# A change to a kernel

A Trainium2 kernel in Tile for eight cores. Each change is traced through the code before it is run; then its result is given, and at the end why.

## The inputs

From the reference program:

~~~python
D_MODEL = 1024
BATCH = 1
SEQ = 512
DEPTH = 1
CHUNK = 64
Q_BLOCK = 128
EPS = 1e-6
D_MIX = D_MODEL
SB_WIDTH = D_MIX // 2
SB_HEADS = 8
SB_HEAD_DIM = SB_WIDTH // SB_HEADS
GLA_WIDTH = D_MIX - SB_WIDTH
GLA_HEADS = 4
GLA_DV = GLA_WIDTH // GLA_HEADS
GLA_DK = GLA_DV // 2
GLA_KEY_WIDTH = GLA_HEADS * GLA_DK
GLA_GATE_RANK = 16
GLA_GATE_TAU = 16.0
IN_SIZES = (SB_WIDTH, SB_WIDTH, SB_WIDTH,
            GLA_KEY_WIDTH, GLA_KEY_WIDTH, GLA_WIDTH,
            GLA_GATE_RANK,
            GLA_WIDTH)
D_IN_PROJ = SB_WIDTH * 3 + GLA_KEY_WIDTH * 2 + GLA_WIDTH + GLA_GATE_RANK + GLA_WIDTH
PEER_HEADS = 8
PEER_N_KEYS = 128
PEER_N_EXPERTS = PEER_N_KEYS * PEER_N_KEYS
PEER_QUERY_DIM = 256
PEER_HALF = PEER_QUERY_DIM // 2
PEER_TOPK = 16
PEER_TOKEN_BLOCK = 128
kernel_name = "hybrid_sb_gla_peer_adaln_block"
_drawn_inputs = setup_float32
def setup_float32(seed: int = 0) -> dict:
    key = jax.random.key(0)
    ks = jax.random.split(key, 16)
    d = D_MODEL
    nrm = jax.random.normal
    return {
        "x": nrm(ks[0], (BATCH, SEQ, d), jnp.float32),
        "c": nrm(ks[1], (BATCH, d), jnp.float32),
        "w_ada": nrm(ks[2], (DEPTH, d, 6 * d), jnp.float32) * (0.5 * d ** -0.5),
        "b_ada": nrm(ks[3], (DEPTH, 6 * d), jnp.float32) * 0.05,
        "w_in": nrm(ks[4], (DEPTH, d, D_IN_PROJ), jnp.float32) * d ** -0.5,
        "w_gla_gate_up": nrm(ks[5], (DEPTH, GLA_GATE_RANK, GLA_KEY_WIDTH), jnp.float32) * GLA_GATE_RANK ** -0.5,
        "b_gla_gate": nrm(ks[6], (DEPTH, GLA_KEY_WIDTH), jnp.float32) * 0.1,
        "g_sb_norm": 1.0 + 0.02 * nrm(ks[7], (DEPTH, SB_WIDTH), jnp.float32),
        "g_gla_norm": 1.0 + 0.02 * nrm(ks[8], (DEPTH, GLA_WIDTH), jnp.float32),
        "w_out": nrm(ks[9], (DEPTH, D_MIX, d), jnp.float32) * D_MIX ** -0.5,
        "w_peer_q": nrm(ks[10], (DEPTH, d, PEER_HEADS * PEER_QUERY_DIM), jnp.float32) * d ** -0.5,
        "peer_keys_a": nrm(ks[11], (DEPTH, PEER_HEADS, PEER_N_KEYS, PEER_HALF), jnp.float32) * PEER_HALF ** -0.5,
        "peer_keys_b": nrm(ks[12], (DEPTH, PEER_HEADS, PEER_N_KEYS, PEER_HALF), jnp.float32) * PEER_HALF ** -0.5,
        "peer_u": nrm(ks[13], (DEPTH, PEER_N_EXPERTS, d), jnp.float32) * d ** -0.5,
        "peer_v": nrm(ks[14], (DEPTH, PEER_N_EXPERTS, d), jnp.float32) * PEER_HEADS ** -0.5,
        "g_final": 1.0 + 0.02 * nrm(ks[15], (d,), jnp.float32),
    }
def setup_float32(seed=0):
    import zlib
    import numpy as np
    out = dict(_drawn_inputs(seed))
    spreads = {}
    factors = {'b_gla_gate': 6.65,
     'g_sb_norm': 125.22,
     'g_gla_norm': 196.848,
     'g_final': 23.561,
     'w_peer_q': 8.0,
     'peer_keys_a': 8.0,
     'peer_keys_b': 8.0,
     'peer_u': 8.0,
     'peer_v': 8.0}
    for name, (base, spread) in spreads.items():
        noise = np.random.default_rng([zlib.crc32(name.encode()), seed]).standard_normal(out[name].shape)
        drawn = base * np.exp(spread * noise) if base else spread * noise
        out[name] = __import__('jax').numpy.asarray(drawn.astype(out[name].dtype))
    for name, factor in factors.items():
        out[name] = (out[name] * factor).astype(out[name].dtype)
    return out
def setup_inputs():
    return {k: jnp.asarray(v).astype(jnp.bfloat16) for k, v in setup_float32(0).items()}
~~~

## The kernel

This version passes the check below. Parts that the changes do not touch are left out, as marked.

~~~python
import math
import concourse.bass as bass
from concourse import mybir
from concourse.kernels.custom_comms.mesh import (
    tile_mesh_allgather_device,
    tile_mesh_alltoall_device,
)
AF = mybir.ActivationFunctionType
OP = mybir.AluOpType
AX = mybir.AxisListType
BF = mybir.dt.bfloat16
F16 = mybir.dt.float16
F32 = mybir.dt.float32
I32 = mybir.dt.int32
G = [list(range(8))]
ALL = ("core_a", "core_b", "hbm")
PAIR = ("core_a", "core_b")
EPS = 1e-6
T = 512
D = 1024
GROUPS = [(0, 1, 16), (1, 1, 8), (2, 2, 5), (4, 4, 3), (8, 8, 1)]
NCAND = 54
DUMP = None
# ... lines 24 to 38 left out
    def __init__(self, eng, link):
        self.eng, self.link, self.on, self.last = eng, link, False, None
    def __getattr__(self, name):
        f = getattr(self.eng, name)
        def call(*a, **k):
            inst = f(*a, **k)
            if hasattr(inst, "ins"):
                if self.on and self.last is not None:
                    self.link(inst, self.last)
                self.last = inst
            return inst
        return call
def kernel(tc, ins, outs):
    nc = tc.nc
    def dump(name, ap):
        if DUMP is not None:
            DUMP(tc, name, ap)
    def after(inst, ref):
        tc.add_manual_dep(inst.ins, ref.ins.name,
                          mybir.DependencyInfo(mybir.DependencyClass.NoSync, mybir.DependencyReason.DATA),
                          reason="order")
        return inst
    V, S, P, PE = InOrder(nc.vector, after), InOrder(nc.scalar, after), nc.gpsimd, InOrder(nc.tensor, after)
    def in_order(on, *engines):
        for e in engines:
            e.on = on
    with tc.sbuf_pool(name="keep", bufs=1) as keep, tc.psum_pool(name="ps", bufs=1) as psp:
        def bank(tag, dt=F32):
            n = 512 if dt == F32 else 1024
            return psp.tile([128, n], dt, tag=tag, name="b" + tag, bufs={"z": 2, "g": 1, "t": 1, "pa": 2, "pb": 2}[tag])
        S.preload_act_table_set("natural_log_exp_and_others")
        identf = keep.tile([128, 128], F32, name="identf")
        ident16 = keep.tile([128, 128], F16, name="ident16")
        identb = keep.tile([128, 128], BF, name="identb")
        onesb = keep.tile([128, 128], BF, name="onesb")
        epst = keep.tile([128, 1], F32, name="epst")
        iota_i = keep.tile([128, 128], I32, name="iota_i")
        UT = keep.tile([128, 8, 2048], BF, name="UT")
        wout = keep.tile([128, 8, D], BF, name="wout", tag="wo")
        wq = keep.tile([128, 8, 256], BF, name="wq")
        keysT = keep.tile([128, 2, 128], F16, name="keysT")
        h2own = keep.tile([128, 2, 8, 32], F16, name="h2own")
        x1T = keep.tile([128, 2, 8, 32], F32, name="x1T")
        H2 = [keep.tile([128, 8, 8, 32], F16, name=f"H2{i}") for i in range(2)]
        modf = keep.tile([128, 48], F32, name="modf")
        PV = keep.tile([128, 64], F32, name="PV")
        SO = keep.tile([128, 2, 8, 32], F16, name="SO")
        RO = keep.tile([128, 2, 8, 32], F16, name="RO")
# ... lines 87 to 96 left out
        def rsq(out, ssq, n, tmp):
            np_ = out.shape[0]
            S.activation(tmp, ssq, AF.Ln, bias=epst[0:np_], scale=1.0 / n)
            return S.activation(out, tmp, AF.Exp, scale=-0.5)
        def ut_block(j, us):
            for kk in range(2):
                b = bank("z", BF)
                for k4 in range(4):
                    for a2 in range(2):
                        k = kk * 4 + k4
                        PE.transpose(b[:, k4 * 256 + a2 * 128:k4 * 256 + (a2 + 1) * 128],
                                     us[j][:, a2, k * 128:(k + 1) * 128], identb[:])
                dst = UT[:, kk * 4:kk * 4 + 4, j * 256:(j + 1) * 256]
                src = b[:].rearrange("p (k e) -> p k e", k=4)
                if kk == 0:
                    S.copy(dst, src)
                else:
                    V.tensor_copy(dst, src)
        with tc.sbuf_pool(name="ph1", bufs=1) as p1:
            p0c = tc.sbuf_pool(name="ph0", bufs=1)
            p0 = p0c.__enter__()
            PR = p1.tile([64, 128], BF, name="PR")
            ccol = p1.tile([128, 1], BF, name="ccol")
            brow = p1.tile([1, 128], BF, name="brow")
            onerow = p1.tile([1, T], BF, name="onerow")
            xt = p0.tile([128, 4, D], BF, name="xt")
            wada = p0.tile([128, 2 * D], BF, name="wada")
            wada2 = keep.tile([128, 4 * D], BF, name="wada2", tag="a1")
            xown = p1.tile([64, D], BF, name="xown")
            WS = p1.tile([128, 8, 320], BF, name="WS")
            WGQK = p1.tile([128, 8, 128], BF, name="WGQK")
            wgr = p0.tile([128, 8, 64], BF, name="wgr")
            wlr = p0.tile([128, 8, 16], BF, name="wlr")
            WZG = p1.tile([128, 8, 128], F16, name="WZG")
            wup = p0.tile([16, 64], BF, name="wup")
            keys = p1.tile([128, 2, 128], BF, name="keys")
            chain = []
            def prefetch(dst, src, depth=2, hold=None):
                d = nc.sync.dma_start(out=dst, in_=src)
                if hold is not None:
                    tc.add_manual_dep(d.ins, hold.ins.name,
                                      mybir.DependencyInfo(mybir.DependencyClass.Sync,
                                                           mybir.DependencyReason.DATA),
                                      reason="keep the queue free")
                if len(chain) >= depth:
                    tc.add_manual_dep(d.ins, chain[-depth].ins.name,
                                      mybir.DependencyInfo(mybir.DependencyClass.Sync,
                                                           mybir.DependencyReason.DATA),
                                      reason="prefetch depth")
                chain.append(d)
            xr = ins["x"][0].rearrange("(i p) d -> p i d", p=128)
            wadar = ins["w_ada"][0]
            nc.sync.dma_start(out=ccol[:], in_=ins["c"].rearrange("a p -> p a"))
            nc.sync.dma_start(out=xt[:, 0], in_=xr[:, 0])
            nc.sync.dma_start(out=wada[:], in_=wadar[:, 0:2 * D])
# ... lines 152 to 155 left out
            V.memset(onerow[:], 1.0)
            P.dma_start(out=PR[0:48, :], in_=ins["b_ada"][0].rearrange("(k p) -> k p", p=128))
            P.dma_start(out=wup[:], in_=ins["w_gla_gate_up"][0])
            P.dma_start(out=PR[48:56, :], in_=ins["g_final"].rearrange("(k p) -> k p", p=128))
            P.dma_start(out=PR[56:57, 0:64], in_=ins["g_sb_norm"][:, :])
            P.dma_start(out=PR[57:58, 0:64], in_=ins["g_gla_norm"][:, :])
            P.dma_start(out=brow[:, 0:64], in_=ins["b_gla_gate"][:, :])
            pid = nc.sync.partition_id()
            g64 = (pid // 2) * 64
            oth = (pid // 2) * 128 + (1 - pid % 2) * 64
            wi = ins["w_in"][0].rearrange("(k p) c -> p k c", p=128)
            def win(dst, base, off, depth=4):
                n = dst.shape[-1]
                src = wi[:, :, base:base + n] if off is None else wi[:, :, bass.ds(off + base, n)]
                prefetch(dst, src, depth)
            win(wlr[:], 2560, None)
            win(wgr[:], 2576, pid * 64)
            win(WS[:, :, 0:64], 0, pid * 64, 2)
            win(WS[:, :, 64:128], 512, pid * 64, 2)
            win(WGQK[:, :, 0:64], 1536, g64)
            win(WGQK[:, :, 64:128], 1792, g64)
            win(WS[:, :, 128:192], 1024, pid * 64)
            win(WS[:, :, 192:256], 2048, pid * 64)
            win(WS[:, :, 256:320], 2048, oth)
            prefetch(wada2[:, 0:2 * D], wadar[:, 2 * D:4 * D], 4)
            prefetch(wada2[:, 2 * D:4 * D], wadar[:, 4 * D:6 * D], 4)
            for hf in range(2):
                prefetch(xown[hf * 32:hf * 32 + 32, :], ins["x"][0][bass.ds(pid * 32 + hf * 256, 32), :], 4)
            prefetch(keys[:, 0], ins["peer_keys_a"][0, 0], 4)
            prefetch(keys[:, 1], ins["peer_keys_b"][0, 0], 4)
            for c in range(2):
                prefetch(wout[0:64, 4 * c:4 * c + 4],
                         ins["w_out"][0][256 * c:256 * c + 256, :].rearrange("(r p) d -> p r d", p=64), 4)
                prefetch(wout[64:128, 4 * c:4 * c + 4],
                         ins["w_out"][0][512 + 256 * c:768 + 256 * c, :].rearrange("(r p) d -> p r d", p=64), 4)
            prefetch(wq[:], ins["w_peer_q"][0].rearrange("(k p) c -> p k c", p=128), 3)
            Ur = ins["peer_u"][0].rearrange("(a b) d -> b a d", b=128)
            Vr = ins["peer_v"][0].rearrange("(a b) d -> b a d", b=128)
            un = []
            for j in range(8):
                u = keep.tile([128, 2, D], BF, name=f"un{j}", tag=f"u{j}")
                prefetch(u[:], Ur[:, 2 * j:2 * j + 2], 2)
                un.append(u)
            trin = p1.tile([128, 128], F16, name="trin")
            nones = p1.tile([128, 128], F16, name="nones")
            negm = p1.tile([128, 128], F16, name="negm")
            m01 = p1.tile([128, 128], mybir.dt.int16, name="m01")
            d0 = p1.tile([64, 2, 128], F16, name="d0")
# ... lines 204 to 213 left out
            P.memset(d0[:, :, 0:1], 0.0)
            P.tensor_scalar(brow[:, 0:64], brow[:, 0:64], -1.0, None, OP.mult)
            cneg = p0.tile([128, 1], F32, name="cneg")
            csig = p0.tile([128, 1], F32, name="csig")
            cT = p1.tile([128, 1], F16, name="cT")
# ... lines 219 to 221 left out
            csl = S.activation(csig[:], csig[:], AF.Exp, scale=-1.0)
            cTi = V.tensor_tensor(cT[:], ccol[:], csig[:], OP.mult)
            mp = bank("t")
            mpart = p1.tile([128, 48], F32, name="mpart")
            mall1 = p0.tile([128, 8, 16], F32, name="mall1")
            mall2 = p1.tile([128, 8, 32], F32, name="mall2")
# ... lines 228 to 231 left out
            ssq = p1.tile([128, 4], F32, name="ssq")
            rx = p1.tile([128, 4], F32, name="rx")
            lx = p1.tile([128, 4], F32, name="lx")
            xn = p0.tile([128, 4, D], F16, name="xn")
            hT = [p1.tile([128, 8, 256], F16, name=f"hT{i}") for i in range(2)]
            for i in range(4):
                if i in (0, 1):
                    junk = p0.tile([128, D], BF, name="junk")
                    after(S.activation(junk[:], xt[:, i], AF.Square, accum_out=ssq[:, i:i + 1]), csl)
                else:
                    junk2 = p0.tile([128, D], BF, name="junk2")
# ... lines 243 to 248 left out
            def xpose(i):
                for k in range(8):
                    o = (k % 4) * 256 + (i % 2) * 128
                    t_ = PE.transpose(xT[(i // 2) * 2 + k // 4][:, o:o + 128], xn[:, i, k * 128:(k + 1) * 128], ident16[:])
                    if i:
                        after(t_, seq[-1])
                seq.append(t_)
            xpose(0)
            wlT = p0.tile([16, D], BF, name="wlT")
            b = bank("pa", BF)
            for k in range(8):
                t_ = after(PE.transpose(b[0:16, k * 128:(k + 1) * 128], wlr[:, k], identb[:]), seq[-1])
            seq.append(t_)
            S.copy(wlT[:], b[0:16, :])
            xpose(1)
            tp = bank("t", BF)
            t_ = after(PE.transpose(tp[:, 0:64], PR[:], identb[0:64, 0:64]), seq[-1])
            seq.append(t_)
            S.copy(PV[:], tp[:, 0:64])
            xpose(2)
            b = bank("pa")
            for k in range(8):
                t_ = after(PE.matmul(b[:, k * 64:(k + 1) * 64], wlT[:, k * 128:(k + 1) * 128], wup[:],
# ... lines 272 to 276 left out
            sc1 = p0.tile([128, 8], F32, name="sc1")
            sc2 = keep.tile([128, 8], F32, name="sc2")
            V.tensor_reduce(modf[:, 0:16], mall1[:].rearrange("p r q -> p q r"), AX.X, OP.add)
            V.tensor_tensor(modf[:, 0:16], modf[:, 0:16], PV[:, 0:16], OP.add)
            V.tensor_scalar(sc1[:], modf[:, 8:16], 1.0, None, OP.add)
            in_order(True, V, S, PE)
            def htile(hf):
                for k in range(8):
                    src = xT[hf * 2 + k // 4][:, (k % 4) * 256:(k % 4 + 1) * 256]
                    if k % 2 == 0:
                        S.activation(hT[hf][:, k], src, AF.Identity, bias=modf[:, k:k + 1], scale=sc1[:, k:k + 1])
                    else:
                        V.tensor_scalar(hT[hf][:, k], src, sc1[:, k:k + 1], modf[:, k:k + 1], OP.mult, OP.add)
            htile(0)
            htile(1)
# ... lines 292 to 294 left out
            az = pa.tile([64, T], F32, name="az")
            mz = pa.tile([64, T], F32, name="mz")
            bc = pa.tile([64, 4, 128], F32, name="bc")
            qT = pa.tile([64, T], F16, name="qT")
            kT = pa.tile([64, T], F16, name="kT")
            mq = pa.tile([64, 4], F32, name="mq")
            mk = pa.tile([64, 4], F32, name="mk")
            qg = pa.tile([64, 4, 128], F32, name="qg")
            kg = pa.tile([64, 4, 128], F32, name="kg")
            qb = pa.tile([64, 4, 128], BF, name="qb")
            kb = pa.tile([64, 4, 128], BF, name="kb")
            fe = pa.tile([64, 3], F32, name="fe")
            vs = pa.tile([128, 4, 64], F16, name="vs")
            vg = pa.tile([128, 4, 128], F16, name="vg")
            gr = pa.tile([64, T], F32, name="gr")
            ngr = pa.tile([64, T], F32, name="ngr")
            sq = pa.tile([64, T], BF, name="sq")
            lr_ = pa.tile([64, T], F32, name="lr_")
            kn = pa.tile([128, 3, 64], BF, name="kn")
            sc = pa.tile([128, 4, 128], F16, name="sc")
            kvs = pa.tile([64, 3, 128], F32, name="kvs")
            stb = pa.tile([64, 3, 128], BF, name="stb")
            sqg = pa.tile([128, T], BF, name="sqg")
            lg = pa.tile([64, T], F32, name="lg")
            og = pa.tile([64, T], F32, name="og")
            xoT = pa.tile([128, 8, 64], F32, name="xoT")
            x1s = pa.tile([128, 2, 8, 32], F32, name="x1s")
            sq2 = pa.tile([128, 2, 8, 32], BF, name="sq2")
            r2 = pa.tile([128, 2, 32], F32, name="r2")
            bzg = bank("g")
            def flat(t, hf):
                return t[:, 2 * hf:2 * hf + 2].rearrange("p c t -> p (c t)")
            def proj(out, wt, hf, bias=None):
                for k in range(8):
                    m = PE.matmul(out, wt[:, k], hT[hf][:, k], start=(k == 0), stop=(k == 7 and bias is None))
                if bias is not None:
                    m = PE.matmul(out, bias, onerow[:, 0:256], start=False, stop=True)
                return m
            def mod2():
                mp2 = bank("t")
                for q in range(32):
                    PE.matmul(mp2[:, q:q + 1], wada2[:, q * 128:(q + 1) * 128], cT[:], start=True, stop=True)
                V.tensor_copy(mpart[:, 16:48], mp2[:, 0:32])
                tile_mesh_allgather_device(tc, mall2[:], mpart[:, 16:48], "R p f -> S p R f", replica_groups=G)
                yield
                b = bank("t", BF)
                for k in range(8):
                    PE.transpose(b[:, k * 64:(k + 1) * 64], xown[:, k * 128:(k + 1) * 128], identb[0:64, 0:64])
                S.copy(xoT[:].rearrange("p k t -> p (k t)"), b[:, 0:512])
                yield
                V.tensor_reduce(modf[:, 16:48], mall2[:].rearrange("p r q -> p q r"), AX.X, OP.add)
                V.tensor_tensor(modf[:, 16:48], modf[:, 16:48], PV[:, 16:48], OP.add)
                V.tensor_scalar(sc2[:], modf[:, 32:40], 1.0, None, OP.add)
                yield
            def attention(hf):
                pt = "pa" if hf == 0 else "pb"
                hs = slice(hf * 256, hf * 256 + 256)
                cs = slice(2 * hf, 2 * hf + 2)
                chunks = range(2 * hf, 2 * hf + 2)
                nk = 2 * hf + 2
                g_ = bzg[:, hs]
                proj(g_, WZG, hf, brow[:])
                bp = bank(pt)
                proj(bp[:, 0:256], WS[:, :, 0:128], hf)
                S.activation(az[:, hs], g_[0:64], AF.Exp)
                S.activation(az[:, hs], az[:, hs], AF.Ln, bias=1.0)
                V.scalar_tensor_tensor(mz[:, hs], az[:, hs], 88.0, g_[0:64], OP.min, OP.max)
                V.tensor_scalar(qT[:, hs], bp[0:64, 0:256], 0.125, None, OP.mult)
                S.copy(kT[:, hs], bp[64:128, 0:256])
                V.tensor_tensor_scan(flat(bc, hf), d0[:].rearrange("p c t -> p (c t)"), mz[:, hs], 0.0, OP.mult, OP.add)
                proj(bp[:, 256:512], WGQK, hf)
                yield 1
                z = {}
                zb = [bank("z") for _ in range(hf + 1)]
                for i in range(nk):
                    d = i - 2 * hf
# ... lines 371 to 376 left out
                    z[i] = zz
                b = bank("t")
                for i in range(2):
                    for k in range(8):
                        PE.matmul(b[:, i * 192:i * 192 + 192], hT[hf][:, k, i * 128:(i + 1) * 128],
                                  WS[:, k, 128:320], start=(k == 0), stop=(k == 7))
                b3 = b[:, 0:384].rearrange("p (i c) -> p i c", i=2)
                V.tensor_scalar(mk[:, cs], bc[:, cs, 63], -1.0 / 16, None, OP.mult)
                V.tensor_scalar(mq[:, cs], bc[:, cs, 63], 1.0 / 16, math.log(0.125), OP.mult, OP.add)
                f0, f1 = (0, 1) if hf == 0 else (1, 3)
                V.tensor_tensor(fe[:, f0:f1], bc[:, f0:f1, 127], bc[:, f0:f1, 63], OP.subtract)
                V.tensor_tensor(fe[:, f0:f1], fe[:, f0:f1], bc[:, f0 + 1:f1 + 1, 63], OP.add)
                sp, sps, sls = {}, [], []
                for i2 in range(hf + 1):
                    n = 384 if i2 == hf else 512
                    sl = pa.tile([128, n], F32, name="sl", tag="sl", bufs=3)
# ... lines 393 to 395 left out
                    if i2 == hf:
                        for c in chunks:
                            S.activation(kg[:, c], bc[:, c], AF.Exp, scale=1.0 / 16, bias=mk[:, c:c + 1])
                for i2 in range(hf + 1):
                    S.activation(sls[i2][:], sls[i2][:], AF.Ln, bias=1.0)
                V.scalar_tensor_tensor(flat(kb, hf), flat(kg, hf), 5.5e34, bp[64:128, 256:512], OP.min, OP.mult)
                V.tensor_copy(vg[:, cs], b3[:, :, 64:192])
                for i2 in range(hf + 1):
                    n = sps[i2]
                    s_ = pa.tile([128, n], F16, name=f"sp{hf}{i2}")
                    V.scalar_tensor_tensor(s_[:], sls[i2][:], 88.0, zb[i2][:, 0:n], OP.min, OP.max)
                    sp[2 * i2], sp[2 * i2 + 1] = s_[:, 0:256], s_[:, 256:n]
                S.copy(vs[:, cs], b3[:, :, 0:64])
                yield 2
                for c in chunks:
                    S.activation(qg[:, c], bc[:, c], AF.Exp, scale=-1.0 / 16, bias=mq[:, c:c + 1])
                S.activation(fe[:, f0:f1], fe[:, f0:f1], AF.Exp, scale=-1.0 / 16)
                bt = bank("t", BF)
                kc = range(2) if hf == 0 else range(2, 3)
                for c in kc:
                    PE.transpose(bt[:, (c - kc[0]) * 64:(c - kc[0] + 1) * 64], kb[:, c], identb[0:64, 0:64])
                V.scalar_tensor_tensor(flat(qb, hf), flat(qg, hf), 5.5e34, bp[0:64, 256:512], OP.min, OP.mult)
                V.tensor_copy(kn[:, kc[0]:kc[-1] + 1].rearrange("p c d -> p (c d)"), bt[:, 0:64 * len(kc)])
                yield 3
                w = {}
                for i2 in range(hf + 1):
                    for i in (2 * i2, 2 * i2 + 1):
                        q0 = 128 if i == nk - 1 else 0
                        PE.matmul(z[i], trin[:], sp[i], start=False, stop=(i == nk - 1), skip_group_check=True)
                        for j in range(i + 1, nk):
                            o = 128 if (j == nk - 1) else 0
                            PE.matmul(z[i][:, o - q0:256 - q0], nones[:], sp[j], start=False, stop=(j == nk - 1),
                                      skip_group_check=True)
                bsk = bank(pt)
                kvc = (0,) if hf == 0 else (1, 2)
                for n_, c in enumerate(kvc):
                    PE.matmul(bsk[0:64, 256 + n_ * 128:384 + n_ * 128], kn[:, c], vg[:, c], start=True, stop=True)
                for c in range(2):
                    PE.matmul(bsk[:, c * 128:(c + 1) * 128], kb[:, 2 * hf + c], qb[:, 2 * hf + c], start=True, stop=True)
                kv0, kv1 = bsk[0:64, 256:384], bsk[0:64, 384:512]
                for i2 in range(hf + 1):
                    n = sps[i2]
                    wi_ = pa.tile([128, n], F16, name=f"w{hf}{i2}")
                    S.activation(wi_[:], zb[i2][:, 0:n], AF.Exp)
                    w[2 * i2], w[2 * i2 + 1] = wi_[:, 0:256], wi_[:, 256:n]
                if hf == 0:
                    V.tensor_scalar(stb[:, 0], kv0, fe[:, 0:1], None, OP.mult)
                else:
                    V.tensor_tensor(kvs[:, 1], kvs[:, 0], kv0, OP.add)
                    V.tensor_scalar(stb[:, 1], kvs[:, 1], fe[:, 1:2], None, OP.mult)
                S.copy(flat(sc, hf), bsk[:, 0:256])
                if hf:
                    V.scalar_tensor_tensor(kvs[:, 2], kvs[:, 1], fe[:, 1:2], kv1, OP.mult, OP.add)
                    V.tensor_scalar(stb[:, 2], kvs[:, 2], fe[:, 2:3], None, OP.mult)
                sci = sc[:, cs].bitcast(mybir.dt.int16)
                V.tensor_tensor(sci, sci, m01[:].unsqueeze(1).to_broadcast([128, 2, 128]), OP.bitwise_and)
                yield 4
                bo = bank(pt)
                for i in range(nk):
                    q0 = 128 if i == nk - 1 else 0
                    PE.matmul(bo[0:64, q0:256], vs[:, i], w[i], start=(i == 0), stop=(i == nk - 1))
                S.activation(sq[:, hs], bo[0:64, 0:256], AF.Square)
                if hf == 0:
                    V.tensor_scalar(kvs[:, 0], kv0, fe[:, 0:1], None, OP.mult)
                bog = bank(pt)
                for c in range(2):
                    o = bog[:, c * 128:(c + 1) * 128]
                    cc_ = 2 * hf + c
                    PE.matmul(o, vg[:, cc_], sc[:, cc_], start=True, stop=(cc_ == 0))
                    if cc_:
                        PE.matmul(o, stb[:, cc_ - 1], qb[:, cc_], start=False, stop=True)
                PE.matmul(bo[0:64, 256:512], onesb[0:64, 0:64], sq[:, hs], start=True, stop=True)
                S.activation(sqg[:, hs], bog[:, 0:256], AF.Square)
# ... lines 469 to 472 left out
                rsq(lr_[:, hs], bo[0:64, 256:512], 64, lr_[:, hs])
                V.scalar_tensor_tensor(gr[:, hs], g_[64:128], PV[0:64, 57:58], ngr[:, hs], OP.mult, OP.mult)
                V.tensor_tensor(og[:, hs], bog[0:64, 0:256], gr[:, hs], OP.mult)
                rsq(lg[:, hs], bog[0:64, 256:512], 128, lg[:, hs])
                V.scalar_tensor_tensor(SO[0:64, hf].rearrange("p s j -> p (s j)"), bo[0:64, 0:256], PV[0:64, 56:57],
                                       lr_[:, hs], OP.mult, OP.mult)
                V.tensor_tensor(SO[64:128, hf].rearrange("p s j -> p (s j)"), og[:, hs], lg[:, hs], OP.mult)
                tile_mesh_alltoall_device(tc, RO[:, hf], SO[:, hf], replica_groups=G)
                yield 5
            def bcast(ap):
                return ap.unsqueeze(2).to_broadcast([128, 8, 32])
            def mixed(hf):
                pt = "pa" if hf == 0 else "pb"
                bm = [bank(pt) for _ in range(2)]
                for db in range(8):
                    b = bm[db % 2][:, (db // 2) * 32:(db // 2 + 1) * 32]
                    for r in range(8):
                        PE.matmul(b, wout[:, r, db * 128:(db + 1) * 128], RO[:, hf, r], start=(r == 0), stop=(r == 7))
                    V.scalar_tensor_tensor(x1T[:, hf, db], b, modf[:, 16 + db:17 + db], xoT[:, db, hf * 32:hf * 32 + 32],
                                           OP.mult, OP.add)
                S.activation(sq2[:, hf], x1T[:, hf], AF.Square)
                P.tensor_tensor(x1s[:, hf], x1T[:, hf], bcast(sc2[:]), OP.mult)
                b2 = bank(pt)
                for k in range(8):
                    PE.matmul(b2[:, 0:32], onesb[:], sq2[:, hf, k], start=(k == 0), stop=(k == 7))
                rsq(r2[:, hf], b2[:, 0:32], D, r2[:, hf])
                V.tensor_tensor(x1s[:, hf], x1s[:, hf], r2[:, hf].unsqueeze(1).to_broadcast([128, 8, 32]), OP.mult)
                V.tensor_tensor(h2own[:, hf], x1s[:, hf], bcast(modf[:, 24:32]), OP.add)
                tile_mesh_allgather_device(tc, H2[hf][:], h2own[:, hf], "R p k t -> S p R k t", replica_groups=G)
            act = [keep.tile([128, 16, 8, 32], F16, name=f"act{i}", tag=f"a{i}") for i in range(2)]
            gl = []
            def rt(ap):
                return ap.rearrange("p (r t) -> p r t", r=8)
            def u_steps(hf, a2):
                b = bank("pa")
                for d in range(2):
                    a = 2 * a2 + d
                    for k in range(8):
                        PE.matmul(rt(b[:, d * 256:(d + 1) * 256]), UT[:, k, a * 128:(a + 1) * 128], H2[hf][:, :, k],
                                  start=(k == 0), stop=(k == 7))
                        if d == 1 and k == 7:
# ... lines 514 to 516 left out
                            else:
                                gl.append(S.activation(dst, b[:], AF.Gelu))
                        yield
            def u_pair(hf, a2):
                for _ in u_steps(hf, a2):
                    pass
            AGB = [keep.tile([128, 3, 32], F16, name=f"AGB{i}") for i in range(2)]
            exps = []
            def route(hf, pt):
                qp = keep.tile([128, 2, 256], F16, name="qp", tag="qp")
                pk = keep.tile([128, 4, 128], I32, name="pk", tag="pk")
                vt = keep.tile([128, 2, 2, 16], F32, name="vt", tag="vt")
                pkf = pk[:].bitcast(F32)
                b = bank(pt)
                for h in range(2):
                    for k in range(8):
                        PE.matmul(rt(b[:, h * 256:(h + 1) * 256]), wq[:, k, h * 128:(h + 1) * 128], H2[hf][:, :, k],
                                  start=(k == 0), stop=(k == 7))
                yield
                S.copy(qp[:].rearrange("p h t -> p (h t)"), b[:])
                b = bank(pt)
# ... lines 538 to 545 left out
                for i in range(4):
                    tmp = keep.tile([128, 128], F32, name="mrt", tag="mrt", bufs=2)
# ... lines 548 to 553 left out
                ia = keep.tile([128, 2, 16], I32, name="ia", tag="ia")
                ib = keep.tile([128, 2, 16], I32, name="ib", tag="ib")
                V.tensor_scalar(ia[:], vti[:, 0], 127, 7, OP.bitwise_and, OP.logical_shift_left)
                V.tensor_scalar(ib[:], vti[:, 1], 127, None, OP.bitwise_and)
                d1 = keep.tile([128, 2, 16], F32, name="d1", tag="d1")
                d2 = keep.tile([128, 2, 16], F32, name="d2", tag="d2")
# ... lines 560 to 562 left out
                cd = keep.tile([128, 2, NCAND], F32, name="cd", tag="cd")
                cc = keep.tile([128, 2, NCAND], I32, name="cc", tag="cc")
# ... lines 565 to 567 left out
                    def view(t):
                        return t[:, :, off:off + m].rearrange("p c (a b) -> p c a b", a=ni)
                    def va(t):
                        return t[:, :, i0:i0 + ni].unsqueeze(3).to_broadcast([128, 2, ni, nj])
                    def vb(t):
                        return t[:, :, 0:nj].unsqueeze(2).to_broadcast([128, 2, ni, nj])
# ... lines 574 to 576 left out
                cp = keep.tile([128, 2, NCAND], I32, name="cp", tag="cp")
                yield
                V.scalar_tensor_tensor(cp[:], cd[:].bitcast(I32), -16384, cc[:], OP.bitwise_and, OP.bitwise_or)
                tt = keep.tile([128, 2, 16], F32, name="tt", tag="tt")
                cpf = cp[:].bitcast(F32)
                for i in range(2):
                    tmp = keep.tile([128, NCAND], F32, name="mrc", tag="mrc", bufs=2)
# ... lines 584 to 588 left out
                xa = keep.tile([128, 2, 16], I32, name="xa", tag="xa")
                xb = keep.tile([128, 2, 16], I32, name="xb", tag="xb")
                xd = keep.tile([128, 2, 16], I32, name="xd", tag="xd")
                X = keep.tile([128, 2, 3, 16], F16, name="X", tag="X")
                V.tensor_scalar(xd[:], tti, -16384, None, OP.bitwise_and)
                pe_ = keep.tile([128, 2, 16], F32, name="pe_", tag="pe_")
# ... lines 595 to 599 left out
                zs = keep.tile([128, 2], F32, name="zs", tag="zs")
                V.tensor_reduce(zs[:], pe_[:], AX.X, OP.add)
                V.reciprocal(zs[:], zs[:])
                V.tensor_tensor(X[:, :, 2], pe_[:], zs[:].unsqueeze(2).to_broadcast([128, 2, 16]), OP.mult)
                yield
                b = bank("t", F16)
                for i in range(2):
                    PE.transpose(b[0:48, i * 128:(i + 1) * 128], X[:, i].rearrange("p x k -> p (x k)"), ident16[:])
                T2 = keep.tile([48, 8, 32], F16, name="T2", tag="T2", bufs=2)
                V.tensor_copy(T2[:].rearrange("p r j -> p (r j)"), b[0:48, 0:256])
                with tc.collective(replica_groups=G, shared_outs=[AGB[hf][:]], sems=1) as c_:
# ... lines 611 to 615 left out
                    c_.wait_inc(recv, inc, acquire=[AGB[hf][:]])
                yield
            def load_v(j):
                v_ = keep.tile([128, 2, D], BF, name=f"VV{j}", tag=f"u{j}")
                prefetch(v_[:], Vr[:, 2 * j:2 * j + 2])
                VV.append(v_)
            VV = []
            A, B, M = attention(0), attention(1), mod2()
            next(A)
            next(A)
            next(M)
            next(B)
            next(A)
            next(A)
            next(B)
            next(A)
            next(M)
            next(B)
            next(M)
            mixed(0)
            next(B)
            b = bank("t", BF)
            for h in range(2):
                PE.transpose(b[:, h * 128:(h + 1) * 128], keys[:, h], identb[:])
            V.tensor_copy(keysT[:].rearrange("p h k -> p (h k)"), b[:, 0:256])
            ut_block(0, un)
            next(B)
            ut_block(1, un)
            RA = route(0, "pa")
            next(RA)
            ut_block(2, un)
            next(RA)
            mixed(1)
            u_pair(0, 0)
            next(RA)
            RB = route(1, "pb")
            for j in range(1, 8):
                if j + 2 < 8:
                    ut_block(j + 2, un)
                u_pair(0, j)
                next(RA, None)
                if j == 4:
                    next(RB)
                    next(RB)
                if j > 4:
                    next(RB, None)
            pac.__exit__(None, None, None)
            for _ in RA:
                pass
            for j in range(8):
                load_v(j)
            for _ in RB:
                pass
        with tc.sbuf_pool(name="ph2", bufs=1, reuse_waits="tile") as p2:
            Gs = keep.tile([128, 4, 8, 16, 16], F16, name="Gs", tag="wo")
            Gr = p2.tile([128, 4, 8, 16, 16], F16, name="Gr")
            NT = 16
            iota2 = p2.tile([128, 128, 16], F16, name="iota2")
            P.tensor_copy(iota2[:], iota_i[:].unsqueeze(2).to_broadcast([128, 128, 16]))
            def onehots(ch):
                A = p2.tile([128, 128, NT], F16, name="A", tag="A", bufs=2)
                B = p2.tile([128, 128, NT], F16, name="B", tag="B", bufs=2)
                def cb(x_):
                    o = (ch % 2) * NT
                    return AGB[ch // 2][:, x_, o:o + NT].unsqueeze(1).to_broadcast([128, 128, NT])
                V.tensor_tensor(A[:], iota2[:], cb(0), OP.is_equal)
                V.tensor_tensor(B[:], iota2[:], cb(1), OP.is_equal)
                V.tensor_tensor(A[:], A[:], cb(2), OP.mult)
                return A, B
            def gates(ch, fill):
                A, B = onehots(ch)
                for t4 in range(NT // 4):
                    b = bank("z")
                    for q in range(4):
                        t = t4 * 4 + q
# ... lines 691 to 693 left out
                    for _ in range(4):
                        next(fill, None)
                for _ in fill:
                    pass
                tile_mesh_alltoall_device(tc, Gr[:, ch].rearrange("p r a t -> p r (a t)"),
                                          Gs[:, ch].rearrange("p s a t -> p s (a t)"), replica_groups=G)
            def weigh(ch, a4):
                av = act[ch // 2][:, a4:a4 + 4, :, (ch % 2) * 16:(ch % 2 + 1) * 16]
                return V.tensor_tensor(av, av, Gr[:, ch, :, a4:a4 + 4].rearrange("p r a t -> p a r t"), OP.mult)
# ... lines 703 to 722 left out
            Ys = p2.tile([128, 2, 4, 8, 2, 32], BF, name="Ys")
            Yr = p2.tile([128, 2, 4, 8, 64], BF, name="Yr")
            x2 = p2.tile([128, 2, 8, 32], F32, name="x2")
            sq3 = p2.tile([128, 2, 8, 32], BF, name="sq3")
            yo = p2.tile([128, 2, 8, 32], F32, name="yo")
            xg = p2.tile([128, 2, 8, 32], BF, name="xg")
            fs = p2.tile([32, 2, 4, 256], BF, name="fs")
            r3 = p2.tile([32, 2], F32, name="r3")
            r3a = [p2.tile([32, 8, 1], F32, name=f"r3a{i}") for i in range(2)]
            FO = [keep.tile([32, 8, 4, 256], BF, name="FO0", tag="wo"), p2.tile([32, 8, 4, 256], BF, name="FO1")]
# ... lines 733 to 739 left out
                def vmm(hf, dp):
                    b = bank(("pa", "pb")[ring[0] % 2])
                    ring[0] += 1
                    for d in range(2):
                        db = 2 * dp + d
                        for a in range(16):
                            PE.matmul(b[:, d * 256:(d + 1) * 256], VV[a // 2][:, a % 2, db * 128:(db + 1) * 128],
                                      act[hf][:, a].rearrange("p r t -> p (r t)"), start=(a == 0), stop=(a == 15))
                    S.copy(Ys[:, hf, dp].rearrange("p r d t -> p d r t"), b[:].rearrange("p (d r t) -> p d r t", d=2, r=8))
                    incs[hf, dp] = yc.remote_dma_broadcast_einops(
                        Yr[:, hf, dp], Ys[:, hf, dp].rearrange("p r d t -> p r (d t)"),
                        remote_sem=yc.sems[hf * 4 + dp], rearrange="R P S F -> S P R F")
# ... lines 752 to 776 left out
                def final(hf):
                    yc.wait_inc(yc.sems[8 + hf], tot[hf], acquire=[FO[hf][:], r3a[hf][:]])
                def store(hf):
                    for r in (0, 6, 1, 2, 7, 3, 4, 5):
                        f = FO[hf][:, r].rearrange("p d e -> p (d e)")
                        if r >= 6:
                            S.activation(f, f, AF.Copy, scale=r3a[hf][:, r])
                        else:
                            V.tensor_scalar(f, f, r3a[hf][:, r], None, OP.mult)
                    for lo, hi in ((0, 1), (1, 3), (3, 6), (6, 8)):
                        nc.sync.dma_start(out=ov[hf][:, lo:hi], in_=FO[hf][:, lo:hi].rearrange("p r d e -> p r (d e)"))
# ... lines 788 to 800 left out
~~~

## The check

Each version is built for the chip and then run in the instruction-level simulator with its race detector on. The run must end, and the outputs must be finite and agree with the reference within bounds. A version can fail by a data race, a semaphore race, a deadlock, NaN or inf, wrong values, a read of memory that it has not written, or a refusal by the build. The simulator fills memory that was never written with NaN and refuses most reads of bytes that still belong to an earlier tile. Tile gives a tile its slot at its first write; tiles of one tag take their slots in the order in which the code first writes them, while other ready work may be reordered; a deadlock over slots is found when the kernel is built.

## Change 1, to the kernel above

~~~diff
--- before.py
+++ after.py
@@ -98,9 +98,9 @@
             np_ = out.shape[0]
             S.activation(tmp, ssq, AF.Ln, bias=epst[0:np_], scale=1.0 / n)
             return S.activation(out, tmp, AF.Exp, scale=-0.5)
-        def ut_block(j, us):
+        def ut_block(j, us, tag="z"):
             for kk in range(2):
-                b = bank("z", BF)
+                b = bank(tag, BF)
                 for k4 in range(4):
                     for a2 in range(2):
                         k = kk * 4 + k4
@@ -180,22 +180,23 @@
             prefetch(wada2[:, 0:2 * D], wadar[:, 2 * D:4 * D], 4)
             prefetch(wada2[:, 2 * D:4 * D], wadar[:, 4 * D:6 * D], 4)
             for hf in range(2):
-                prefetch(xown[hf * 32:hf * 32 + 32, :], ins["x"][0][bass.ds(pid * 32 + hf * 256, 32), :], 4)
-            prefetch(keys[:, 0], ins["peer_keys_a"][0, 0], 4)
-            prefetch(keys[:, 1], ins["peer_keys_b"][0, 0], 4)
+                prefetch(xown[hf * 32:hf * 32 + 32, :], ins["x"][0][bass.ds(pid * 32 + hf * 256, 32), :], 6)
+            prefetch(keys[:, 0], ins["peer_keys_a"][0, 0], 6)
+            prefetch(keys[:, 1], ins["peer_keys_b"][0, 0], 6)
             for c in range(2):
                 prefetch(wout[0:64, 4 * c:4 * c + 4],
-                         ins["w_out"][0][256 * c:256 * c + 256, :].rearrange("(r p) d -> p r d", p=64), 4)
+                         ins["w_out"][0][256 * c:256 * c + 256, :].rearrange("(r p) d -> p r d", p=64), 5)
                 prefetch(wout[64:128, 4 * c:4 * c + 4],
-                         ins["w_out"][0][512 + 256 * c:768 + 256 * c, :].rearrange("(r p) d -> p r d", p=64), 4)
+                         ins["w_out"][0][512 + 256 * c:768 + 256 * c, :].rearrange("(r p) d -> p r d", p=64), 5)
             prefetch(wq[:], ins["w_peer_q"][0].rearrange("(k p) c -> p k c", p=128), 3)
             Ur = ins["peer_u"][0].rearrange("(a b) d -> b a d", b=128)
             Vr = ins["peer_v"][0].rearrange("(a b) d -> b a d", b=128)
             un = []
-            for j in range(8):
+            def fetch_u(j, hold=None):
                 u = keep.tile([128, 2, D], BF, name=f"un{j}", tag=f"u{j}")
-                prefetch(u[:], Ur[:, 2 * j:2 * j + 2], 2)
+                prefetch(u[:], Ur[:, 2 * j:2 * j + 2], 2, hold)
                 un.append(u)
+            fetch_u(0)
             trin = p1.tile([128, 128], F16, name="trin")
             nones = p1.tile([128, 128], F16, name="nones")
             negm = p1.tile([128, 128], F16, name="negm")
@@ -283,7 +284,7 @@
             def htile(hf):
                 for k in range(8):
                     src = xT[hf * 2 + k // 4][:, (k % 4) * 256:(k % 4 + 1) * 256]
-                    if k % 2 == 0:
+                    if k < 4:
                         S.activation(hT[hf][:, k], src, AF.Identity, bias=modf[:, k:k + 1], scale=sc1[:, k:k + 1])
                     else:
                         V.tensor_scalar(hT[hf][:, k], src, sc1[:, k:k + 1], modf[:, k:k + 1], OP.mult, OP.add)
@@ -325,7 +326,7 @@
             def flat(t, hf):
                 return t[:, 2 * hf:2 * hf + 2].rearrange("p c t -> p (c t)")
             def proj(out, wt, hf, bias=None):
-                for k in range(8):
+                for k in (0, 4, 1, 5, 2, 6, 3, 7):
                     m = PE.matmul(out, wt[:, k], hT[hf][:, k], start=(k == 0), stop=(k == 7 and bias is None))
                 if bias is not None:
                     m = PE.matmul(out, bias, onerow[:, 0:256], start=False, stop=True)
@@ -356,13 +357,15 @@
                 proj(g_, WZG, hf, brow[:])
                 bp = bank(pt)
                 proj(bp[:, 0:256], WS[:, :, 0:128], hf)
+                bgk = bank(pt)
+                proj(bgk[:, 0:256], WGQK, hf)
+                yield 0
                 S.activation(az[:, hs], g_[0:64], AF.Exp)
                 S.activation(az[:, hs], az[:, hs], AF.Ln, bias=1.0)
                 V.scalar_tensor_tensor(mz[:, hs], az[:, hs], 88.0, g_[0:64], OP.min, OP.max)
                 V.tensor_scalar(qT[:, hs], bp[0:64, 0:256], 0.125, None, OP.mult)
                 S.copy(kT[:, hs], bp[64:128, 0:256])
                 V.tensor_tensor_scan(flat(bc, hf), d0[:].rearrange("p c t -> p (c t)"), mz[:, hs], 0.0, OP.mult, OP.add)
-                proj(bp[:, 256:512], WGQK, hf)
                 yield 1
                 z = {}
                 zb = [bank("z") for _ in range(hf + 1)]
@@ -381,6 +384,7 @@
                         PE.matmul(b[:, i * 192:i * 192 + 192], hT[hf][:, k, i * 128:(i + 1) * 128],
                                   WS[:, k, 128:320], start=(k == 0), stop=(k == 7))
                 b3 = b[:, 0:384].rearrange("p (i c) -> p i c", i=2)
+                yield 2
                 V.tensor_scalar(mk[:, cs], bc[:, cs, 63], -1.0 / 16, None, OP.mult)
                 V.tensor_scalar(mq[:, cs], bc[:, cs, 63], 1.0 / 16, math.log(0.125), OP.mult, OP.add)
                 f0, f1 = (0, 1) if hf == 0 else (1, 3)
@@ -398,7 +402,7 @@
                             S.activation(kg[:, c], bc[:, c], AF.Exp, scale=1.0 / 16, bias=mk[:, c:c + 1])
                 for i2 in range(hf + 1):
                     S.activation(sls[i2][:], sls[i2][:], AF.Ln, bias=1.0)
-                V.scalar_tensor_tensor(flat(kb, hf), flat(kg, hf), 5.5e34, bp[64:128, 256:512], OP.min, OP.mult)
+                V.scalar_tensor_tensor(flat(kb, hf), flat(kg, hf), 5.5e34, bgk[64:128, 0:256], OP.min, OP.mult)
                 V.tensor_copy(vg[:, cs], b3[:, :, 64:192])
                 for i2 in range(hf + 1):
                     n = sps[i2]
@@ -414,7 +418,7 @@
                 kc = range(2) if hf == 0 else range(2, 3)
                 for c in kc:
                     PE.transpose(bt[:, (c - kc[0]) * 64:(c - kc[0] + 1) * 64], kb[:, c], identb[0:64, 0:64])
-                V.scalar_tensor_tensor(flat(qb, hf), flat(qg, hf), 5.5e34, bp[0:64, 256:512], OP.min, OP.mult)
+                V.scalar_tensor_tensor(flat(qb, hf), flat(qg, hf), 5.5e34, bgk[0:64, 0:256], OP.min, OP.mult)
                 V.tensor_copy(kn[:, kc[0]:kc[-1] + 1].rearrange("p c d -> p (c d)"), bt[:, 0:64 * len(kc)])
                 yield 3
                 w = {}
@@ -483,13 +487,19 @@
                 return ap.unsqueeze(2).to_broadcast([128, 8, 32])
             def mixed(hf):
                 pt = "pa" if hf == 0 else "pb"
-                bm = [bank(pt) for _ in range(2)]
-                for db in range(8):
-                    b = bm[db % 2][:, (db // 2) * 32:(db // 2 + 1) * 32]
-                    for r in range(8):
-                        PE.matmul(b, wout[:, r, db * 128:(db + 1) * 128], RO[:, hf, r], start=(r == 0), stop=(r == 7))
-                    V.scalar_tensor_tensor(x1T[:, hf, db], b, modf[:, 16 + db:17 + db], xoT[:, db, hf * 32:hf * 32 + 32],
-                                           OP.mult, OP.add)
+                for b4 in range(2):
+                    bm = bank(pt)
+                    for db in range(4 * b4, 4 * b4 + 4):
+                        o = (db % 4) * 32
+                        for r in range(8):
+                            PE.matmul(bm[:, o:o + 32], wout[:, r, db * 128:(db + 1) * 128], RO[:, hf, r],
+                                      start=(r == 0), stop=(r == 7))
+                    d4 = slice(4 * b4, 4 * b4 + 4)
+                    x1_ = x1T[:, hf, d4]
+                    V.tensor_tensor(x1_, bm[:, 0:128].rearrange("p (d t) -> p d t", d=4),
+                                    modf[:, 16 + 4 * b4:20 + 4 * b4].unsqueeze(2).to_broadcast([128, 4, 32]), OP.mult)
+                    V.tensor_tensor(x1_, x1_, xoT[:, d4, hf * 32:hf * 32 + 32], OP.add)
+                yield
                 S.activation(sq2[:, hf], x1T[:, hf], AF.Square)
                 P.tensor_tensor(x1s[:, hf], x1T[:, hf], bcast(sc2[:]), OP.mult)
                 b2 = bank(pt)
@@ -499,6 +509,7 @@
                 V.tensor_tensor(x1s[:, hf], x1s[:, hf], r2[:, hf].unsqueeze(1).to_broadcast([128, 8, 32]), OP.mult)
                 V.tensor_tensor(h2own[:, hf], x1s[:, hf], bcast(modf[:, 24:32]), OP.add)
                 tile_mesh_allgather_device(tc, H2[hf][:], h2own[:, hf], "R p k t -> S p R k t", replica_groups=G)
+                yield
             act = [keep.tile([128, 16, 8, 32], F16, name=f"act{i}", tag=f"a{i}") for i in range(2)]
             gl = []
             def rt(ap):
@@ -620,45 +631,45 @@
                 prefetch(v_[:], Vr[:, 2 * j:2 * j + 2])
                 VV.append(v_)
             VV = []
-            A, B, M = attention(0), attention(1), mod2()
-            next(A)
-            next(A)
-            next(M)
-            next(B)
-            next(A)
-            next(A)
-            next(B)
-            next(A)
-            next(M)
-            next(B)
-            next(M)
-            mixed(0)
-            next(B)
+            A, B, M, XA, XB = attention(0), attention(1), mod2(), mixed(0), mixed(1)
+            def step(g, n=1):
+                for _ in range(n):
+                    next(g, None)
+            step(A, 5)
+            step(M)
+            step(A)
+            step(B)
+            step(M, 2)
+            step(B)
+            step(XA)
+            step(B)
+            step(XA)
             b = bank("t", BF)
             for h in range(2):
                 PE.transpose(b[:, h * 128:(h + 1) * 128], keys[:, h], identb[:])
             V.tensor_copy(keysT[:].rearrange("p h k -> p (h k)"), b[:, 0:256])
-            ut_block(0, un)
-            next(B)
-            ut_block(1, un)
-            RA = route(0, "pa")
-            next(RA)
-            ut_block(2, un)
-            next(RA)
-            mixed(1)
+            step(B)
+            ut_block(0, un, "pa")
+            step(B, 2)
+            RA, RB = route(0, "pa"), route(1, "pb")
+            step(RA)
+            for j in range(1, 8):
+                fetch_u(j, PE.last)
+            step(RA)
             u_pair(0, 0)
-            next(RA)
-            RB = route(1, "pb")
+            step(B)
             for j in range(1, 8):
-                if j + 2 < 8:
-                    ut_block(j + 2, un)
+                ut_block(j, un)
+                if j == 2:
+                    step(XB)
+                step(RA)
                 u_pair(0, j)
-                next(RA, None)
-                if j == 4:
-                    next(RB)
-                    next(RB)
-                if j > 4:
-                    next(RB, None)
+                if j == 2:
+                    step(XB)
+                if j == 5:
+                    step(RB, 2)
+                if j > 5:
+                    step(RB)
             pac.__exit__(None, None, None)
             for _ in RA:
                 pass
~~~

### Trace

1. The diff, hunk by hunk.
 - `ut_block` gains `tag="z"`, the PSUM tag of its banks.
 - Prefetch depths: `xown` and `keys` go 4 to 6, `wout` goes 4 to 5. The loop over `un` becomes `fetch_u(j, hold)`, with only `fetch_u(0)` called at once (tags u0..u7).
 - `htile`: S takes k 0..3 and V takes k 4..7 of `hT`.
 - `proj`: k order 0,4,1,5,2,6,3,7.
 - `attention`: the WGQK projection moves to a new bank `bgk` (tag pa or pb, bufs 2), and a `yield 0` is added.
 - `attention`: a new `yield 2` after the matmuls into `b = bank("t")`.
 - `kb` and `qb` read `bgk` instead of `bp[:, 256:512]`.
 - `mixed` uses one bank per four d-blocks, with two V instructions for `x1T`, and becomes a generator with two yields.
 - The driver is rewritten with `step`, and RA, RB, XA and XB advance in a new order.

2. Prefetch depth and `fetch_u`. `chain[-depth]` with depth 6 needs six earlier entries. By `xown` the chain holds the nine `win` calls and two `wada2` loads, so the index is valid. `fetch_u(j, PE.last)` runs after the second `step` group of RA has begun. `PE.last` is then a PE instruction already traced, and no PE work before it needs un1..un7, because `ut_block(0, un, "pa")` reads only un[0] and `ut_block(1..7)` come later in the text. The line `un.append(u)` precedes each use. No cycle appears here.

3. `htile` and `proj`. All eight k of `hT[hf]` are still written. The new order begins with k=0 (`start`) and ends with k=7 (`stop` when there is no bias), so the flags still sit on the first and last matmul. The Trainium skill's PSUM page lets the first matmul clear a whole bank's has-written bits. `bgk` sits in a bank apart from `bp`, so its start clears nothing of the other group.

4. Ring pa in `attention(0)`. `bp` takes one slot and `bgk` the other. `bsk` needs the slot of `bp`, whose last readers are `qT` and `kT`, both traced earlier. `bo` needs `bgk`, last read by `qb`, also earlier. `bog` needs `bsk`, last read by the `kvs[:, 0]` line just before it. The ring closes within one generator.

5. `mixed`. Its first bank has 128 columns filled by four groups run one after another in disjoint 32-column ranges. The first V `tensor_tensor` has one PSUM input and a broadcast from `modf`; the second has two SBUF inputs, both starting at partition 0. Both are legal. `b2` is the third bank of the tag, and its slot comes free after the V read of the first bank, traced before it.

6. Segments of `attention` are counted next. The printed yields are now 0, 1, the new 2, the old 2 (after `S.copy(vs[:, cs], ...)`), 3, 4, 5: seven in all. The hunk offsets stay at +4 from line 398 through line 483, so the old `yield 2` was not removed. The segments are: 1 projections; 2 softplus and scan; 3 z and `b = bank("t")` matmuls; 4 `mk`, `kg`, `kb`, `vg`, `vs`; 5 `qg`, `bt`, `qb`, `kn`; 6 z sums, `bsk`, `sc`; 7 `bo`, `SO`, the all-to-all into `RO`.

7. Steps of A: `step(A, 5)` and `step(A)`, six in total. No other line steps A, and no loop drains it. Is segment 7 of A ever traced? By these lines it is not. Then `SO[:, 0]`, the all-to-all to `RO[:, 0]`, and `V.tensor_scalar(kvs[:, 0], kv0, ...)` are all missing. Yet `step(XA)` traces the matmuls reading `RO[:, hf, r]` with hf = 0, and segment 6 of B reads `kvs[:, 0]` in `V.tensor_tensor(kvs[:, 1], kvs[:, 0], kv0, OP.add)`. No printed line writes either before its read. Some initialisation lines are left out, but none is printed for these.

8. Steps of B, with tag "t" (`bufs` 1) followed alongside. B step 1 reaches yield 0 and touches no "t". `step(M, 2)` transposes `xown` into a "t" bank and copies it out in the same segment, so that bank is freed. B step 2 reaches yield 1. `step(XA)` uses pa only. B step 3 runs segment 3: `b = bank("t")`, sixteen matmuls into `b[:, i * 192:i * 192 + 192]`, then stops at the new `yield 2`. The readers of this bank, `V.tensor_copy(vg[:, cs], b3[:, :, 64:192])` and `S.copy(vs[:, cs], b3[:, :, 0:64])`, belong to segment 4.

9. What is traced before segment 4 of B? The second `step(XA)`, then the keys block: `b = bank("t", BF)`, two `PE.transpose(b[:, h * 128:...], keys[:, h], identb[:])`, and `V.tensor_copy(keysT[:]..., b[:, 0:256])`. Only then does `step(B)` run segment 4. In the version before the change the keys block stood after B's fourth `next`, when the old segment holding both matmuls and copies was long complete.

10. Can the keys bank get a slot? The tag has one. B's bank is written first, in text order, and its release depends on all its accessors, including the `vg` copy on V and the `vs` copy on S. The keys transpose therefore waits for the `vg` copy. The keysT copy on V waits for the transpose. `in_order(True, V, S, PE)` is in force, so `call` links each V instruction to the previous one with `self.link(inst, self.last)`. The `vg` copy therefore stands behind the keysT copy.

11. The cycle: transpose of keys needs the "t" slot; the slot needs `vg` copied; `vg` needs the keysT copy ahead of it on V; the keysT copy needs the transpose. Could the scheduler reorder out of this? The links of `InOrder` forbid it on V, and the keysT copy also cannot read before its transposes. Could the second bank displace the first? Tiles of one tag are first written in code order, and `bufs` for "t" is 1. The cycle holds on every schedule.

12. Remaining places. `ut_block(0, un, "pa")` takes two pa banks after XA's last read of pa, and each is copied out within its own kk. B's two z banks live until the `w` activations in segment 6, reached by `step(B, 2)`; `ut_block(1, ...)` on z comes after that, so the z ring is safe. `step(B)` after `u_pair(0, 0)` is the seventh, so B itself finishes before `step(XB)` at j == 2. Parts of `route` and `u_steps` are left out, so their bank use cannot be followed fully.

13. Weighing. Two faults stand out: A's last segment never traced, giving reads of `RO[:, 0]` and `kvs[:, 0]` that nothing printed writes, and the cycle over the single "t" slot. The second is met while the kernel is built, before any simulated read can return unwritten bytes. The first is the matmuls of `mixed(0)` reading a tile whose first printed write comes later in the same PE order. The forecast is a deadlock over slots found by the build, with an unwritten read as the alternative.

Verdict before the run: it deadlocks (chance of passing: 3 in 100).

### Result

The version deadlocked.

~~~text
concourse.bass_interp.DeadlockException: Deadlock detected!
Tile bt_675 (needed by I-676, InstMatmult from kernel.py::44) is waiting for a slot of tag 't' of pool 'ps' (bufs=1); all of that tag's slots are held by bt_637.
If the tiles on a line above must be live at the same time, raise bufs= for their tag or give some of them another tag.
Core 0, ins I-677, InstMatmult from kernel.py::44 deadlocked waiting for instruction I-676, InstMatmult from kernel.py::44 to start in instruction I-677
Core 0, ins I-678, InstTensorCopy from kernel.py::44 deadlocked waiting for instruction I-676, InstMatmult from kernel.py::44 to complete in instruction I-678
Core 0, ins I-688, InstActivation from kernel.py::44 deadlocked waiting for inst
~~~

## Trying a fix

Steps 10 and 11 found it: `bt_675` is the keys bank, I-676 and I-677 its transposes, I-678 the `keysT` copy, and `bt_637` B's bank, unread until segment 4. Step 7's missing seventh step of A also needs mending, before `step(XA)`.

~~~diff
--- before.py
+++ after.py
@@ -640,4 +640,5 @@
             step(A)
             step(B)
+            step(A)
             step(M, 2)
             step(B)
@@ -645,9 +646,9 @@
             step(B)
             step(XA)
+            step(B)
             b = bank("t", BF)
             for h in range(2):
                 PE.transpose(b[:, h * 128:(h + 1) * 128], keys[:, h], identb[:])
             V.tensor_copy(keysT[:].rearrange("p h k -> p (h k)"), b[:, 0:256])
-            step(B)
             ut_block(0, un, "pa")
             step(B, 2)
~~~

B's `vg` and `vs` copies now precede the keys bank in text, so the one "t" slot comes free. A gets seven steps, B keeps seven, and `RO[:, 0]` and `kvs[:, 0]` are written before their reads. The pa ring stays closed: `bo` and `bog` are read out before `mixed(0)`. RA and RB keep their former spacing over the shared tags. The left-out lines of `route` and `xT` remain a moderate risk. Chance of passing: 86 in 100.

The patched version passed the check.

The run confirms that the two edits together clear the build and pass; it was not run on a chip. It does not confirm A's added step by itself, since no run tried it alone. The patch cures the slot cycle and keeps the new yields. The keys transposes are now traced after B's segment 4 instead of before it. No other printed place needs mending.

## Why change 1 failed

The deciding rule is that tiles of one tag take their slots in code order and tag "t" has one slot (`"t": 1` in `bank`). It comes from the kernel's code and the stated check. Before the change one segment of `attention` held both the sixteen matmuls and the copies out of that bank, and the keys block came after B's fourth `next`. The new `yield 2` and the new driver put the keys block between those matmuls and those copies, and `in_order(True, V, S, PE)` holds the `vg` copy behind the `keysT` copy, which itself needs the slot.

The second fault has its own rule: a generator's segment exists in the program only if the driver steps to it. A has seven segments, so it needs seven steps before `mixed(0)` reads `RO[:, 0]`.

On a chip. The build stops while the instructions are being ordered, so no program exists and nothing reaches a chip.

The trace in hindsight. Steps 8 to 11 decided it and fit the message; the recount of seven segments, six steps of A and seven of B holds.

Step 2 is false in "after the second `step` group of RA has begun": `fetch_u(j, PE.last)` stands after the first `step(RA)` and before the second. Step 13 is false in "whose first printed write comes later in the same PE order": A's seventh segment is never stepped, so no printed line that is traced writes `RO[:, 0]`. B's later write to the tile is an all-to-all into `RO[:, 1]`, which is not a PE instruction.

The second fault in step 7, `RO[:, 0]` and `kvs[:, 0]` read without a printed write, was never run alone. The patched version lacks it, since A gets seven steps. The first result settles that the slot cycle is met first.

To carry over. When a new yield splits the writes of a tile from its reads, list every block the driver traces between the two segments. A cycle arises where such a block needs a slot of the same tag, none is free, and the first tile's reads stand behind that block through engine order or through data. Recount the driver's steps against the new number of yields.
